# Order of the gate and value projections in the token-tile loop of the three four-head phases (mLSTM, retention, GLA), on TensorE and ScalarE

A Trainium2 kernel in raw Bass, reviewed for correctness before it was run.

## The reference

~~~python
import math
import jax, jax.numpy as jnp
from jax import lax
import numpy as np
D_MODEL = 1024
BATCH = 1
SEQ = 512
DEPTH = 2
DEC_BATCH = 1
DEC_SEQ = 64
PAST_LEN = 512
F32 = jnp.float32
CHUNK = 64
N_EVEN = (DEPTH + 1) // 2
N_ODD = DEPTH // 2
EPS = 1e-6
A_HEADS = 4
A_DK = D_MODEL // A_HEADS
A_DV = D_MODEL // A_HEADS
A_QK = A_HEADS * A_DK
A_W = A_HEADS * A_DV
B_HEADS = 4
B_DK = D_MODEL // B_HEADS
B_DV = D_MODEL // B_HEADS
B_QK = B_HEADS * B_DK
B_W = B_HEADS * B_DV
ROPE_BASE = 10000.0
C_HEADS = 4
C_DK = D_MODEL // 2 // C_HEADS
C_DV = D_MODEL // C_HEADS
C_QK = C_HEADS * C_DK
C_W = C_HEADS * C_DV
C_RANK = 16
C_TAU = 16.0
D_DK = 128
D_DV = 128
D_HEADS = D_MODEL // D_DK
D_QK = D_HEADS * D_DK
D_W = D_HEADS * D_DV
CONV_W = 4
CONV_CH = 2 * D_QK + D_W
EVEN_IN = 2 * A_QK + 2 * A_W + 2 * B_QK + B_W + A_W + B_W + 2 * A_HEADS
ODD_IN = 2 * C_QK + C_W + C_RANK + 2 * D_QK + D_W + 2 * D_HEADS + C_W + D_W
kernel_name = 'hybrid_stream_mlstm_ret_gla_gdn'
def _split(t, sizes):
    return jnp.split(t, [int(s) for s in np.cumsum(sizes)[:-1]], axis=-1)
def _heads(t, n_heads):
    return t.astype(F32).reshape(t.shape[0], t.shape[1], n_heads, -1)
def _rmsnorm(x, g):
    xf = x.astype(F32)
    return xf * lax.rsqrt(jnp.mean(xf * xf, axis=-1, keepdims=True) + EPS) * g
def _head_rmsnorm(o):
    o = o * lax.rsqrt(jnp.mean(o * o, axis=-1, keepdims=True) + EPS)
    return o.reshape(o.shape[0], o.shape[1], -1)
def _l2norm(x):
    return x * lax.rsqrt(jnp.sum(x * x, axis=-1, keepdims=True) + EPS)
def _rope(x, pos):
    half = x.shape[-1] // 2
    inv = ROPE_BASE ** (-jnp.arange(half, dtype=F32) / half)
    ang = pos[:, None] * inv[None, :]
    cos = jnp.cos(ang)[None, :, None, :]
    sin = jnp.sin(ang)[None, :, None, :]
    x1, x2 = x[..., :half], x[..., half:]
    return jnp.concatenate([x1 * cos - x2 * sin, x1 * sin + x2 * cos], axis=-1)
def _chunk_len(T):
    if T % CHUNK == 0:
        return CHUNK
    return T if T < CHUNK else math.gcd(T, CHUNK)
def _to_chunks(t, cs):
    b, T, h = t.shape[:3]
    t = t.reshape((b, T // cs, cs, h) + t.shape[3:])
    return jnp.moveaxis(t, (1, 3), (0, 2))
def _from_chunks(o):
    o = jnp.moveaxis(o, (0, 2), (1, 3))
    return o.reshape(o.shape[0], o.shape[1] * o.shape[2], o.shape[3], o.shape[4])
def _mlstm_chunked(q, k, v, i_pre, log_f, C0, n0, m0):
    T = q.shape[1]
    cs = _chunk_len(T)
    causal = jnp.tril(jnp.ones((cs, cs), dtype=bool))
    qc, kc, vc = (_to_chunks(t, cs) for t in (q, k, v))
    ic = _to_chunks(i_pre, cs)
    b = jnp.cumsum(_to_chunks(log_f, cs), axis=-1)
    dmat = jnp.where(causal, b[..., :, None] - b[..., None, :] + ic[..., None, :], -jnp.inf)
    dmax = jnp.max(dmat, axis=-1)
    qk = jnp.einsum('nbhtd,nbhsd->nbhts', qc, kc)
    g_end = b[..., -1:] - b + ic
    def step(carry, inp):
        C, n, m = carry
        q_c, k_c, v_c, b_c, d_c, dmx_c, qk_c, ge_c = inp
        inter = b_c + m[..., None]
        m_t = jnp.maximum(inter, dmx_c)
        s = qk_c * jnp.exp(d_c - m_t[..., None])
        w_inter = jnp.exp(inter - m_t)
        num = jnp.einsum('bhts,bhsv->bhtv', s, v_c) + w_inter[..., None] * jnp.einsum('bhtd,bhdv->bhtv', q_c, C)
        den = jnp.sum(s, axis=-1) + w_inter * jnp.einsum('bhtd,bhd->bht', q_c, n)
        h = num / jnp.maximum(jnp.abs(den), jnp.exp(-m_t))[..., None]
        m_new = m_t[..., -1]
        kw = k_c * jnp.exp(ge_c - m_new[..., None])[..., None]
        dec = jnp.exp(b_c[..., -1] + m - m_new)
        C = dec[..., None, None] * C + jnp.einsum('bhsd,bhsv->bhdv', kw, v_c)
        n = dec[..., None] * n + jnp.sum(kw, axis=2)
        return (C, n, m_new), h
    init = (C0.astype(F32), n0.astype(F32), m0.astype(F32))
    (C, n, m), h = lax.scan(step, init, (qc, kc, vc, b, dmat, dmax, qk, g_end))
    return _from_chunks(h), C, n, m
def _retention_chunked(q, k, v, S0):
    T = q.shape[1]
    cs = _chunk_len(T)
    lg = jnp.log(1.0 - 2.0 ** (-5.0 - jnp.arange(B_HEADS, dtype=F32)))
    t = jnp.arange(cs, dtype=F32)
    causal = jnp.tril(jnp.ones((cs, cs), dtype=bool))
    diff = jnp.maximum(t[:, None] - t[None, :], 0.0)
    dec_intra = jnp.where(causal[None], jnp.exp(diff[None] * lg[:, None, None]), 0.0)
    q_dec = jnp.exp((t + 1.0)[None, :] * lg[:, None])
    k_dec = jnp.exp((cs - 1.0 - t)[None, :] * lg[:, None])
    c_dec = jnp.exp(cs * lg)
    qc, kc, vc = (_to_chunks(x, cs) for x in (q, k, v))
    o_intra = jnp.einsum('nbhts,nbhsv->nbhtv', jnp.einsum('nbhtd,nbhsd->nbhts', qc, kc) * dec_intra, vc)
    qd = qc * q_dec[..., None]
    kd = kc * k_dec[..., None]
    def step(S, inp):
        q_c, k_c, v_c = inp
        o = jnp.einsum('bhtd,bhdv->bhtv', q_c, S)
        S = c_dec[:, None, None] * S + jnp.einsum('bhsd,bhsv->bhdv', k_c, v_c)
        return S, o
    S, o_inter = lax.scan(step, S0.astype(F32), (qd, kd, vc))
    return _from_chunks(o_intra + o_inter), S
def _gla_chunked(q, k, v, log_a, S0):
    T = q.shape[1]
    cs = _chunk_len(T)
    causal = jnp.tril(jnp.ones((cs, cs), dtype=bool))
    qc, kc, vc = (_to_chunks(x, cs) for x in (q, k, v))
    b = jnp.cumsum(_to_chunks(log_a, cs), axis=3)
    q_t = qc * jnp.exp(b)
    k_t = kc * jnp.exp(-b)
    s = jnp.where(causal, jnp.einsum('nbhtd,nbhsd->nbhts', q_t, k_t), 0.0)
    o_intra = jnp.einsum('nbhts,nbhsv->nbhtv', s, vc)
    b_last = b[..., -1:, :]
    k_end = kc * jnp.exp(b_last - b)
    a_end = jnp.exp(b_last[..., 0, :])
    def step(S, inp):
        q_c, k_c, v_c, a_c = inp
        o = jnp.einsum('bhtd,bhdv->bhtv', q_c, S)
        S = a_c[..., None] * S + jnp.einsum('bhsd,bhsv->bhdv', k_c, v_c)
        return S, o
    S, o_inter = lax.scan(step, S0.astype(F32), (q_t, k_end, vc, a_end))
    return _from_chunks(o_intra + o_inter), S
def _gdn_chunked(q, k, v, g, beta, S0):
    T = q.shape[1]
    cs = _chunk_len(T)
    dv = v.shape[-1]
    causal = jnp.tril(jnp.ones((cs, cs), dtype=bool))
    strict = jnp.tril(jnp.ones((cs, cs), dtype=bool), -1)
    qc, kc, vc = (_to_chunks(x, cs) for x in (q, k, v))
    G = jnp.cumsum(_to_chunks(g, cs), axis=-1)
    bc = _to_chunks(beta, cs)[..., None]
    gam = jnp.exp(jnp.where(causal, G[..., :, None] - G[..., None, :], -jnp.inf))
    kb = kc * bc
    a_mat = jnp.where(strict, jnp.einsum('nbhtd,nbhsd->nbhts', kb, kc) * gam, 0.0)
    eye = jnp.eye(cs, dtype=F32)
    rhs = jnp.concatenate([vc * bc, kb * jnp.exp(G)[..., None]], axis=-1)
    sol = lax.linalg.triangular_solve(a_mat + eye, rhs, left_side=True, lower=True, unit_diagonal=True)
    u0, w = sol[..., :dv], sol[..., dv:]
    attn = jnp.einsum('nbhtd,nbhsd->nbhts', qc, kc) * gam
    qg = qc * jnp.exp(G)[..., None]
    kg = kc * jnp.exp(G[..., -1:] - G)[..., None]
    g_last = jnp.exp(G[..., -1])
    def step(S, inp):
        u0_c, w_c, qg_c, at_c, kg_c, gl_c = inp
        u = u0_c - jnp.einsum('bhtd,bhdv->bhtv', w_c, S)
        o = jnp.einsum('bhtd,bhdv->bhtv', qg_c, S) + jnp.einsum('bhts,bhsv->bhtv', at_c, u)
        S = gl_c[..., None, None] * S + jnp.einsum('bhsd,bhsv->bhdv', kg_c, u)
        return S, o
    S, o = lax.scan(step, S0.astype(F32), (u0, w, qg, attn, kg, g_last))
    return _from_chunks(o), S
def _even_mixer(h, pos, w_in, b_if, g_head, w_out, C0, n0, m0, S0):
    sizes = [A_QK, A_QK, A_W, A_W, B_QK, B_QK, B_W, A_W, B_W, 2 * A_HEADS]
    qa, ka, va, oa, qb, kb, vb, za, zb, gif = _split(h @ w_in, sizes)
    gif = gif.astype(F32) + b_if
    i_pre = gif[..., :A_HEADS]
    log_f = jax.nn.log_sigmoid(gif[..., A_HEADS:])
    ha, C, n, m = _mlstm_chunked(_heads(qa, A_HEADS), _heads(ka, A_HEADS) * A_DK ** -0.5,
                                 _heads(va, A_HEADS), i_pre, log_f, C0, n0, m0)
    ha = ha * jax.nn.sigmoid(_heads(oa, A_HEADS))
    qr = _rope(_heads(qb, B_HEADS), pos) * B_DK ** -0.5
    kr = _rope(_heads(kb, B_HEADS), pos)
    hb, S = _retention_chunked(qr, kr, _heads(vb, B_HEADS), S0)
    o = jnp.concatenate([_head_rmsnorm(ha), _head_rmsnorm(hb)], axis=-1) * g_head
    z = jax.nn.silu(jnp.concatenate([za, zb], axis=-1).astype(F32))
    return (o * z) @ w_out, C, n, m, S
def _odd_mixer(h, w_in, w_a2, b_a2, conv_w, a_log, dt_bias, g_head, w_out, Sg0, Sd0, buf0):
    bsz, T, _ = h.shape
    sizes = [C_QK, C_QK, C_W, C_RANK, D_QK, D_QK, D_W, D_HEADS, D_HEADS, C_W, D_W]
    qc, kc, vc, a1, qd, kd, vd, ad, bd, zc, zd = _split(h @ w_in, sizes)
    log_a = jax.nn.log_sigmoid(a1.astype(F32) @ w_a2 + b_a2) / C_TAU
    hc, Sg = _gla_chunked(_heads(qc, C_HEADS) * C_DK ** -0.5, _heads(kc, C_HEADS), _heads(vc, C_HEADS),
                          log_a.reshape(bsz, T, C_HEADS, C_DK), Sg0)
    qkv = jnp.concatenate([qd, kd, vd], axis=-1).astype(F32)
    full = jnp.concatenate([buf0.astype(F32), qkv], axis=1)
    conv = sum(full[:, j:j + T] * conv_w[j] for j in range(CONV_W))
    qd, kd, vd = _split(jax.nn.silu(conv), [D_QK, D_QK, D_W])
    qd = _l2norm(_heads(qd, D_HEADS)) * D_DK ** -0.5
    kd = _l2norm(_heads(kd, D_HEADS))
    g = -jnp.exp(a_log) * jax.nn.softplus(ad.astype(F32) + dt_bias)
    beta = jax.nn.sigmoid(bd.astype(F32))
    hd, Sd = _gdn_chunked(qd, kd, _heads(vd, D_HEADS), g, beta, Sd0)
    o = jnp.concatenate([_head_rmsnorm(hc), _head_rmsnorm(hd)], axis=-1) * g_head
    z = jax.nn.silu(jnp.concatenate([zc, zd], axis=-1).astype(F32))
    return (o * z) @ w_out, Sg, Sd, full[:, T:]
def _trunk(x, c, pos, st_C, st_n, st_m, st_ret, st_gla, st_gdn, st_conv,
           w_ada, b_ada, g_pre, g_post, w_in_even, b_if_even, g_head_even, w_out_even,
           w_in_odd, w_a2, b_a2, conv_w, a_log, dt_bias, g_head_odd, w_out_odd):
    nC, nn_, nm, nret, ngla, ngdn, nconv = [], [], [], [], [], [], []
    cs = jax.nn.silu(c.astype(F32))
    for l in range(DEPTH):
        mod = cs @ w_ada[l] + b_ada[l]
        shift, scale, gate = jnp.split(mod[:, None, :], 3, axis=-1)
        h = _rmsnorm(x, g_pre[l]) * (1.0 + scale) + shift
        j = l // 2
        if l % 2 == 0:
            y, C, n, m, S = _even_mixer(h, pos, w_in_even[j], b_if_even[j], g_head_even[j], w_out_even[j],
                                        st_C[j], st_n[j], st_m[j], st_ret[j])
            nC.append(C); nn_.append(n); nm.append(m); nret.append(S)
        else:
            y, Sg, Sd, buf = _odd_mixer(h, w_in_odd[j], w_a2[j], b_a2[j], conv_w[j], a_log[j], dt_bias[j],
                                        g_head_odd[j], w_out_odd[j], st_gla[j], st_gdn[j], st_conv[j])
            ngla.append(Sg); ngdn.append(Sd); nconv.append(buf)
        x = (x + gate * _rmsnorm(y, g_post[l])).astype(x.dtype)
    return (x, jnp.stack(nC), jnp.stack(nn_), jnp.stack(nm), jnp.stack(nret),
            jnp.stack(ngla), jnp.stack(ngdn), jnp.stack(nconv))
def setup_inputs(seed: int = 0) -> dict:
    key = jax.random.key(seed)
    ks = jax.random.split(key, 32)
    def nrm(i, shape, s):
        return jax.random.normal(ks[i], shape, F32) * s
    dt = jnp.exp(jax.random.uniform(ks[25], (N_ODD, D_HEADS), F32, minval=math.log(1e-3), maxval=math.log(1e-1)))
    return {
        'x_prompt': nrm(0, (BATCH, SEQ, D_MODEL), 1.0),
        'x_sample': nrm(1, (DEC_BATCH, DEC_SEQ, D_MODEL), 1.0),
        'c_prompt': nrm(2, (BATCH, D_MODEL), 1.0),
        'c_sample': nrm(3, (DEC_BATCH, D_MODEL), 1.0),
        'state_mlstm_C': nrm(4, (N_EVEN, DEC_BATCH, A_HEADS, A_DK, A_DV), 0.3),
        'state_mlstm_n': nrm(5, (N_EVEN, DEC_BATCH, A_HEADS, A_DK), 0.3),
        'state_mlstm_m': nrm(6, (N_EVEN, DEC_BATCH, A_HEADS), 1.0),
        'state_ret': nrm(7, (N_EVEN, DEC_BATCH, B_HEADS, B_DK, B_DV), 1.0),
        'state_gla': nrm(8, (N_ODD, DEC_BATCH, C_HEADS, C_DK, C_DV), 1.0),
        'state_gdn': nrm(9, (N_ODD, DEC_BATCH, D_HEADS, D_DK, D_DV), 0.3),
        'cache_gdn_conv': nrm(10, (N_ODD, DEC_BATCH, CONV_W - 1, CONV_CH), 1.0),
        'w_ada': nrm(11, (DEPTH, D_MODEL, 3 * D_MODEL), D_MODEL ** -0.5),
        'b_ada': nrm(12, (DEPTH, 3 * D_MODEL), 0.02),
        'g_pre': 1.0 + nrm(13, (DEPTH, D_MODEL), 0.02),
        'g_post': 1.0 + nrm(14, (DEPTH, D_MODEL), 0.02),
        'w_in_even': nrm(15, (N_EVEN, D_MODEL, EVEN_IN), D_MODEL ** -0.5),
        'b_if_even': jnp.concatenate([nrm(16, (N_EVEN, A_HEADS), 0.1),
                                      jnp.linspace(3.0, 6.0, A_HEADS, dtype=F32)[None, :] + nrm(17, (N_EVEN, A_HEADS), 0.1)], axis=-1),
        'g_head_even': 1.0 + nrm(18, (N_EVEN, A_W + B_W), 0.02),
        'w_out_even': nrm(19, (N_EVEN, A_W + B_W, D_MODEL), (A_W + B_W) ** -0.5),
        'w_in_odd': nrm(20, (N_ODD, D_MODEL, ODD_IN), D_MODEL ** -0.5),
        'w_a2': nrm(21, (N_ODD, C_RANK, C_QK), C_RANK ** -0.5),
        'b_a2': nrm(22, (N_ODD, C_QK), 0.1),
        'conv_w': nrm(23, (N_ODD, CONV_W, CONV_CH), CONV_W ** -0.5),
        'a_log': jnp.log(jax.random.uniform(ks[24], (N_ODD, D_HEADS), F32, minval=1.0, maxval=16.0)),
        'dt_bias': dt + jnp.log(-jnp.expm1(-dt)),
        'g_head_odd': 1.0 + nrm(26, (N_ODD, C_W + D_W), 0.02),
        'w_out_odd': nrm(27, (N_ODD, C_W + D_W, D_MODEL), (C_W + D_W) ** -0.5),
    }
def reference(x_prompt, x_sample, c_prompt, c_sample, state_mlstm_C, state_mlstm_n, state_mlstm_m,
              state_ret, state_gla, state_gdn, cache_gdn_conv, w_ada, b_ada, g_pre, g_post,
              w_in_even, b_if_even, g_head_even, w_out_even, w_in_odd, w_a2, b_a2, conv_w,
              a_log, dt_bias, g_head_odd, w_out_odd):
    bp = x_prompt.shape[0]
    pos_p = jnp.arange(x_prompt.shape[1], dtype=F32)
    pos_s = PAST_LEN + jnp.arange(x_sample.shape[1], dtype=F32)
    z_C = jnp.zeros((N_EVEN, bp, A_HEADS, A_DK, A_DV), F32)
    z_n = jnp.zeros((N_EVEN, bp, A_HEADS, A_DK), F32)
    z_m = jnp.zeros((N_EVEN, bp, A_HEADS), F32)
    z_ret = jnp.zeros((N_EVEN, bp, B_HEADS, B_DK, B_DV), F32)
    z_gla = jnp.zeros((N_ODD, bp, C_HEADS, C_DK, C_DV), F32)
    z_gdn = jnp.zeros((N_ODD, bp, D_HEADS, D_DK, D_DV), F32)
    z_conv = jnp.zeros((N_ODD, bp, CONV_W - 1, CONV_CH), F32)
    y_p, pC, pn, pm, pret, pgla, pgdn, pconv = _trunk(
        x_prompt, c_prompt, pos_p, z_C, z_n, z_m, z_ret, z_gla, z_gdn, z_conv,
        w_ada, b_ada, g_pre, g_post, w_in_even, b_if_even, g_head_even, w_out_even,
        w_in_odd, w_a2, b_a2, conv_w, a_log, dt_bias, g_head_odd, w_out_odd)
    y_s, sC, sn, sm, sret, sgla, sgdn, sconv = _trunk(
        x_sample, c_sample, pos_s, state_mlstm_C, state_mlstm_n, state_mlstm_m, state_ret,
        state_gla, state_gdn, cache_gdn_conv,
        w_ada, b_ada, g_pre, g_post, w_in_even, b_if_even, g_head_even, w_out_even,
        w_in_odd, w_a2, b_a2, conv_w, a_log, dt_bias, g_head_odd, w_out_odd)
    return (y_p, y_s, pC, pn, pm, pret, pgla, pgdn, pconv, sC, sn, sm, sret, sgla, sgdn, sconv)
_drawn_inputs = setup_inputs
def setup_inputs(seed=0):
    import zlib
    import numpy as np
    out = dict(_drawn_inputs(seed))
    spreads = {}
    factors = {'g_post': 3.704, 'g_head_even': 3.633, 'g_head_odd': 6.45}
    for name, (base, spread) in spreads.items():
        noise = np.random.default_rng([zlib.crc32(name.encode()), seed]).standard_normal(out[name].shape)
        drawn = base * np.exp(spread * noise) if base else spread * noise
        out[name] = __import__('jax').numpy.asarray(drawn.astype(out[name].dtype))
    for name, factor in factors.items():
        out[name] = (out[name] * factor).astype(out[name].dtype)
    return out
~~~

## The kernel before

This version passed the check below.

Parts that the change does not touch are left out, as marked.

~~~python
from contextlib import ExitStack
import numpy as np
import concourse.bass as bass
from concourse import mybir
F32 = mybir.dt.float32
F32R = mybir.dt.float32r
U32 = mybir.dt.uint32
ACT = mybir.ActivationFunctionType
ALU = mybir.AluOpType
AX = mybir.AxisListType
P = 128
D = 1024
KT = D // P
SEQ, DEC = 512, 64
TOK = SEQ + DEC
HALF = TOK // 2
PT = SEQ // P
T = PT + 1
EPS = 1e-6
NEG = -1e30
EVEN_H, GLA_H, GDN_H = 4, 4, 8
RANK = 16
LEVELS = (1, 2, 4, 8, 16, 32, 64)
COND = [0] * PT + [1]
# ... lines 25 to 71 left out
class Phase:
# ... lines 73 to 82 left out
    def sb(self, name, shape, dt=F32):
        return self.ctx.enter_context(self.nc.sbuf_tensor(f"{self.name}_{name}", shape, dt))
    def counter(self, name, per=1, lead=1):
        first = self.first * lead
        s = Signal(self.nc.alloc_semaphore(f"{self.name}_{name}"), per, first)
# ... lines 88 to 100 left out
def setup(nc, M, IN, OUT):
    with Phase(nc, "setup") as ph:
# ... lines 103 to 114 left out
        vec_copied = ph.counter("vec_copied", 2)
        tanh_done = ph.counter("tanh_done")
        cs_half = ph.counter("silu_c_half")
        cs_ready = ph.counter("silu_c_ready")
# ... lines 119 to 124 left out
        PS = M["ps"]
        with nc.Block() as block:
# ... lines 127 to 175 left out
            def _(act):
                act.wait_ge(*vec_copied.done(0, 1))
                act.activation(tc[:], M["vec"][:, 0:16], ACT.Tanh, scale=0.5).then_inc(tanh_done.sem, 1)
            @block.vector
            def _(dve):
                dve.wait_ge(*vec_psum.done(0, 0))
                dve.tensor_copy(M["vec"][:], PS[7][:, 0:68]).then_inc(vec_copied.sem, 1)
                dve.tensor_copy(M["conv"][:], PS[7][:, 128:224]).then_inc(vec_copied.sem, 1)
                dve.wait_ge(*tanh_done.done(0, 0))
                dve.scalar_tensor_tensor(tc[:], tc[:], 1.0, M["vec"][:, 0:16], ALU.add, ALU.mult).then_inc(cs_half.sem, 1)
                dve.wait_ge(*cs_half.done(0, 0))
# ... lines 187 to 205 left out
def norm_steps(ph, M, l):
    S = {n: ph.counter(n, k) for n, k in (("sq", T), ("mean", T), ("rstd", T), ("xn", T), ("xT_psum", 2 * T),
                                         ("hT_act", T), ("hT_dve", T))}
    PS = M["ps"]
# ... lines 210 to 212 left out
    def act_steps(act):
# ... lines 214 to 218 left out
        for t in range(T):
            act.wait_ge(*S["xT_psum"].done(0, 2 * t))
            for k in range(4):
                last = act.activation(M["hT"][:, k, cols(t)], PS[2 * (t % 2)][:, k * P:k * P + rows(t)], ACT.Identity,
                                      bias=M["modT"][:, l, k, COND[t]:COND[t] + 1],
                                      scale=M["modT"][:, l, KT + k, COND[t]:COND[t] + 1])
            last.then_inc(S["hT_act"].sem, 1)
    def pool_steps(pool):
        for t in range(T):
            R = rows(t)
# ... lines 229 to 232 left out
    def dve_steps(dve):
        def scale(t):
            R = rows(t)
# ... lines 236 to 238 left out
            dve.tensor_scalar(xn[0:R, t % 2, :], M["x"][0:R, t, :], rs[0:R, t:t + 1], None, ALU.mult).then_inc(S["xn"].sem, 1)
        scale(0)
        for t in range(T):
            if t + 1 < T:
                scale(t + 1)
            dve.wait_ge(*S["xT_psum"].done(0, 2 * t + 1))
            for k in range(4, KT):
# ... lines 246 to 249 left out
    def pe_steps(pe):
        for t in range(T):
            R = rows(t)
# ... lines 253 to 282 left out
def log_sigmoid(act, dve, x, a, b, out, S, turn=0):
# ... lines 284 to 289 left out
    act.wait_ge(*S["abs"].done(turn, 0))
    act.activation(b, a, ACT.Exp, scale=-1.0).then_inc(S["exp"].sem, 1)
    act.wait_ge(*S["plus"].done(turn, 0))
    act.activation(a, b, ACT.Ln).then_inc(S["log"].sem, 1)
FIRST_TILES = {"mlstm": ("w_in_even", (0, P)), "retention": ("w_in_even", (4 * D, 4 * D + P)), "gla": ("w_in_odd", (0, 512)),
# ... lines 295 to 308 left out
def even_gates(nc, M, IN, OUT):
    with Phase(nc, "even_gates") as ph:
# ... lines 311 to 314 left out
        H = EVEN_H
# ... lines 316 to 326 left out
        wl = sig("w_gates_loaded", 16 * 6)
        proj, copied = sig("gates_psum", 2), sig("gates_copied", 4)
        S = {n: sig("ls_" + n) for n in ("abs", "exp", "plus", "log")}
        lk = sig("vector_step")
# ... lines 331 to 334 left out
        PS = M["ps"]
# ... lines 336 to 430 left out
def heads(nc, M, IN, OUT, kind):
    H, DV = 4, 256
    DT = {"A": 2, "B": 2, "C": 1}[kind]
    NV = DV + 1 if kind == "A" else DV
    NG = 2 * DV if kind == "A" else DV
    CT = 2 * DT
    NA = 2 if kind == "C" else 0
    NP = NA + 2 * CT
# ... lines 439 to 447 left out
    QS = (P if kind == "C" else DV) ** -0.5
    PS = M["ps"]
    with Phase(nc, {"A": "mlstm", "B": "retention", "C": "gla"}[kind], first=1) as ph:
# ... lines 451 to 453 left out
        qkh, qkl = (sb(n, [P, 2, KT, P], F32R) for n in ("w_qk_high", "w_qk_low"))
        vh, vl = (sb(n, [P, KT, NG + DV], F32R) for n in ("w_v_high", "w_v_low"))
        qk = sb("qkT", [P, CT, TOK]) if kind == "B" else M["gT"][:, 8:8 + CT, :]
        v = sb("v", [P, NV])
        th = sb("tanh", [P, NG])
        zs = sb("z_silu", [P, DV])
        sT = sb("scores", [P, P])
# ... lines 461 to 484 left out
        NC = (NG + DV) // P
# ... lines 486 to 492 left out
        filled = sig("filled")
        (gates_psum, tanh_done, gates_used, v_psum, v_copied, scores_psum, scores_ready, kw_ready,
         nums_psum, intra_copied, state_psum, state_ready, squared, mean_ready, rstd_ready, g_ready, gT_psum,
         gT_copied) = (sig(n, T) for n in (
             "gates_psum", "tanh_done", "gates_used", "v_psum", "v_copied", "scores_psum",
             "scores_ready", "kw_ready", "nums_psum", "intra_copied", "state_psum", "state_ready", "squared",
             "mean_ready", "rstd_ready", "g_ready", "gT_psum", "gT_copied"))
        num_ready = sig("num_ready", PT)
        if kind == "A":
            den, hg_ready = sig("den_step", 4 * T), sig("h_gated_ready", T)
        NL = {"A": 0, "B": 11, "C": 5}[kind]
        lk = sig("vector_step", NL)
# ... lines 505 to 528 left out
        def low_v(dve, h, c):
            if c < 2:
                dve.wait_ge(*v_psum.before(h, 0))
            dve.wait_ge(*v_high.done(h, c))
            dve.tensor_tensor(vl[:, :, c * P:(c + 1) * P], rv[:, c % 2], vh[:, :, c * P:(c + 1) * P].bitcast(F32), ALU.subtract
                              ).then_inc(v_low.sem, 1)
        nc.all_engine_barrier()
        with nc.Block() as block:
            @block.sync
            def _(sp):
                def load_qk(h, ct):
                    c0 = q0 + ct * P if ct < DT else k0 + (ct - DT) * P
                    sp.dma_start(rqk[:, ct % 2], w_in[:, :, bass.ds(h * (DT * P) + c0, P)]).then_inc(wql[ct % 2].sem, 16)
                def turn(h, ahead):
                    if kind == "C":
                        sp.wait_ge(*qk_psum.before(h, 0))
                        sp.dma_start(wa[:], IN["w_a2"][0][:, bass.ds(h * P, P)]).then_inc(wal.sem, 16)
                    for ct in range(2, CT):
                        sp.wait_ge(*qk_low.done(h, ct - 2))
                        load_qk(h, ct)
                    for c in range(NC):
                        c0 = (gates0 + [v0])[c // 2] + c % 2 * P
                        sp.wait_ge(*(v_low.done(h, c - 2) if c >= 2 else v_low.before(h, 0)))
                        sp.dma_start(rv[:, c % 2], w_in[:, :, bass.ds(h * DV + c0, P)]).then_inc(wvl[c % 2].sem, 16)
                    if ahead is not None:
                        for ct in range(2):
                            sp.wait_ge(*qk_low.done(h, CT - 2 + ct))
                            load_qk(ahead, ct)
                for ct in range(2):
                    sp.sem_inc(wql[ct].sem, 16)
                with sp.Fori(0, H - 1) as h:
                    turn(h, h + 1)
                turn(H - 1, None)
                sp.wait_ge(*qk_low.done(H - 1, CT - 1))
                sp.wait_ge(*v_low.done(H - 1, NC - 1))
                first.start(sp)
                first.finish(sp)
                sp.wait_ge(*p_st.before(H, 0))
                sp.wait_ge(*s_st.before(H, 0))
            @block.gpsimd
            def _(pool):
                with pool.Fori(0, H) as h:
                    for t in range(T):
                        R = rows(t)
                        pool.wait_ge(*squared.done(h, t))
                        pool.sem_inc(M.passed, 1)
                        pool.tensor_scalar(sm[0:R, 4:5], sm[0:R, 3:4], ms_scale, EPS, ALU.mult, ALU.add).then_inc(mean_ready.sem, 1)
                        pool.wait_ge(*mean_ready.done(h, t))
                        pool.tensor_tensor(sm[0:R, 5:6], sm[0:R, 4:5], M.c("half", R), ALU.pow).then_inc(rstd_ready.sem, 1)
            @block.tensor
            def _(pe):
                def turn_g(h, t):
                    pe.wait_ge(*g_ready.done(h, t))
                    pe.wait_ge(*gT_copied.before(h, t))
                    pe.sem_inc(M.passed, 1)
                    R = rows(t)
                    for d in range(2):
                        last = pe.transpose(PS[7][:, d * P:d * P + R], g[0:R, d * P:(d + 1) * P], M.c("ident", R, R))
                    last.then_inc(gT_psum.sem, 1)
                def turn(h, previous):
                    pe.wait_ge(*state_ready.before(h, 0))
                    if kind == "C":
                        pe.wait_ge(*wal.done(h, 15))
                        for n in range(2):
                            pe.wait_ge(*qk_copied.before(h, 0))
                            pe.matmul(PS[n][:, 0:HALF], wa[:], M["a1T"][:, n * HALF:(n + 1) * HALF],
                                      start=True, stop=True).then_inc(qk_psum.sem, 1)
                        if previous is not None:
                            turn_g(previous, T - 1)
                    for ct in range(CT):
                        pe.wait_ge(*qk_low.done(h, ct))
                        for half in range(2):
                            n = NA + 2 * ct + half
                            pe.wait_ge(*(qk_copied.done(h, n - 2) if n >= 2 else qk_copied.before(h, 0)))
                            to = slice(half * HALF, (half + 1) * HALF)
                            for k in range(KT):
                                last = split_matmul(pe, PS[half][:, 0:HALF], (qkh[:, ct % 2, k, :], qkl[:, ct % 2, k, :]),
                                                    (M["hT_high"][:, k, to], M["hT_low"][:, k, to]), k == 0, k == KT - 1)
                            last.then_inc(qk_psum.sem, 1)
                        if kind != "C" and ct == 0 and previous is not None:
                            turn_g(previous, T - 1)
                    def project(t, c0, n, out):
                        for k in range(KT):
                            last = split_matmul(pe, out, (M["hT_high"][:, k, cols(t)], M["hT_low"][:, k, cols(t)]),
                                                (vh[:, k, c0:c0 + n], vl[:, k, c0:c0 + n]), k == 0, k == KT - 1)
                        return last
                    def project_v(t):
                        pe.wait_ge(*v_copied.before(h, t))
                        project(t, NG, DV, PS[3][0:rows(t), 0:DV]).then_inc(v_psum.sem, 1)
                    for t in range(T):
                        R, cs = rows(t), cols(t)
                        if t == 0:
                            pe.wait_ge(*v_low.done(h, NG // P - 1))
                        pe.wait_ge(*gates_used.before(h, t))
                        project(t, 0, NG, PS[2][0:R, 0:NG]).then_inc(gates_psum.sem, 1)
                        if t == 0:
                            pe.wait_ge(*v_low.done(h, NC - 1))
                            project_v(t)
                            pe.wait_ge(*(qk_copied.done(h, NP - 1) if kind == "A" else qk_ready.done(h, 0)))
                        pe.wait_ge(*kw_ready.before(h, t))
                        matmul_chain(pe, PS[4][0:R, 0:R], [(qk[:, DT + d, cs], qk[:, d, cs]) for d in range(DT)])
                        for d in range(DT):
                            last = pe.transpose(PS[4][0:R, (d + 1) * P:(d + 2) * P], qk[:, DT + d, cs], M.c("ident", P, P))
                        last.then_inc(scores_psum.sem, 1)
                        if t:
                            project_v(t)
                        if t and kind != "C":
                            pe.wait_ge(*num_ready.before(h, t - 1))
                            pe.wait_ge(*(sl.done(h, sl.per - 1) if t == PT else state_ready.before(h, t)))
                            matmul_chain(pe, PS[5][0:R, 0:NV], [(qk[:, d, cs], St[t // PT][:, d, :]) for d in range(DT)])
                        pe.wait_ge(*scores_ready.done(h, t))
                        pe.wait_ge(*v_copied.done(h, t))
                        pe.wait_ge(*intra_copied.before(h, t))
                        pairs = [(sT[0:R, 0:R], v[0:R, :])]
                        if t and kind == "C":
                            pe.wait_ge(*sc_ready.done(h, t - 1))
                            pairs.append((qk[:, 0, cs], Sc[:]))
                        pe.sem_inc(M.passed, 1)
                        matmul_chain(pe, PS[6][0:R, 0:NV], pairs).then_inc(nums_psum.sem, 1)
                        pe.wait_ge(*kw_ready.done(h, t))
                        pe.wait_ge(*(nS_ready if kind == "C" else state_ready).before(h, t))
                        pe.sem_inc(M.passed, 1)
                        for d in range(DT):
                            last = pe.matmul(PS[d][:, 0:NV], kw[0:R, d * P:(d + 1) * P], v[0:R, :], start=True, stop=True)
                        last.then_inc(state_psum.sem, 1)
                        if t:
                            turn_g(h, t - 1)
                turn(0, None)
                with pe.Fori(1, H) as h:
                    turn(h, h - 1)
                turn_g(H - 1, T - 1)
            @block.scalar
            def _(act):
                def turn(h, ahead):
                    for n in range(NP):
                        ct, half = (n - NA) // 2, n % 2
                        act.wait_ge(*qk_psum.done(h, n))
                        to = slice(half * HALF, (half + 1) * HALF)
                        if n < NA:
                            act.sem_inc(M.passed, 1)
                            act.activation(la[:, to], PS[half][:, 0:HALF], ACT.Identity, bias=M["vec"][:, bass.ds(h + 64, 1)]
                                           ).then_inc(qk_copied.sem, 1)
                            if n == NA - 1:
                                log_sigmoid(act, None, None, lb[:], lc[:], None, Lg, h)
                        else:
                            scale = QS if (ct >= DT) == (kind == "A") else 1.0
                            act.activation((qk if kind == "A" else raw)[:, ct, to], PS[half][:, 0:HALF], ACT.Copy,
                                           scale=scale).then_inc(qk_copied.sem, 1)
                        if kind == "C" and n == NA + 1:
                            act.wait_ge(*shifted.done(h, 0))
                            act.activation(lb[:], la[:], ACT.Exp).then_inc(exps.sem, 1)
                            act.activation(lc[:], la[:], ACT.Exp, scale=-1.0).then_inc(exps.sem, 1)
                            act.activation(eend[:], ends[:], ACT.Exp).then_inc(exps.sem, 1)
                        if half == 1 and 2 <= ct + 2 < CT:
                            high_qk(act, h, ct + 2)
                        for c in range(NC):
                            if after[c] == n:
                                high_v(act, h, c)
                        if n == NP - 2:
                            act.wait_ge(*s_st.before(h, 0))
                            src = S_in[bass.ds(h, 1)].rearrange("a (d p) v -> p (a d) v", p=P)
                            act.dma_start(St[1][:, :, 0:DV], src).then_inc(sl.sem, 16)
                            if kind == "A":
                                n_in = IN["state_mlstm_n"][0, 0][bass.ds(h, 1)].rearrange("a (d p b) -> p (a d) b", p=P, b=1)
                                act.dma_start(St[1][:, :, DV:NV], n_in, allow_slow_non_contiguous=True).then_inc(sl.sem, 16)
                    for t in range(T):
                        R = rows(t)
                        if kind == "A":
                            act.wait_ge(*logit_ready.done(h, t))
                            act.activation(E[0:R, 0:R], arg[0:R, 0:R], ACT.Exp).then_inc(decay_ready.sem, 1)
                        act.wait_ge(*gates_psum.done(h, t))
                        act.wait_ge(*(hg_ready if kind == "A" else gates_used).before(h, t))
                        act.activation(th[0:R, :], PS[2][0:R, 0:NG], ACT.Tanh, scale=0.5).then_inc(tanh_done.sem, 1)
                        act.wait_ge(*v_psum.done(h, t))
                        act.wait_ge(*state_psum.before(h, t))
                        act.activation(v[0:R, 0:DV], PS[3][0:R, 0:DV], ACT.Copy).then_inc(v_copied.sem, 1)
                        act.wait_ge(*nums_psum.done(h, t))
                        act.wait_ge(*g_ready.before(h, t))
                        act.activation(num_a[0:R, :], PS[6][0:R, 0:NV], ACT.Copy).then_inc(intra_copied.sem, 1)
                        if kind == "A":
                            act.wait_ge(*hg_ready.done(h, t))
                        elif kind == "B" and t:
                            act.wait_ge(*num_ready.done(h, t - 1))
                        else:
                            act.wait_ge(*intra_copied.done(h, t))
                        src = hg if kind == "A" else (num if kind == "B" and t else num_a)
                        act.activation(sq[0:R, :], src[0:R, 0:DV], ACT.Square, accum_out=sm[0:R, 3:4]).then_inc(squared.sem, 1)
                        if t in (1, 2):
                            high_qk(act, ahead, t - 1)
                        if t >= PT - 1:
                            i = t - PT + 1
                            act.wait_ge(*state_ready.done(h, t))
                            st = (p_st, s_st)[i]
                            act.dma_start((pS, sS)[i][bass.ds(h, 1)].rearrange("a (d p) v -> p (a d) v", p=P),
                                           St[i][:, :, 0:DV]).then_inc(st.sem, 16)
                            if kind == "A":
                                n_out = OUT[("pn", "sn")[i]][0, 0][bass.ds(h, 1)].rearrange("a (d p b) -> p (a d) b", p=P, b=1)
                                act.dma_start(n_out, St[i][:, :, DV:NV], allow_slow_non_contiguous=True).then_inc(st.sem, 16)
                for ct in range(2):
                    high_qk(act, 0, ct)
                with act.Fori(0, H - 1) as h:
                    turn(h, h + 1)
                turn(H - 1, None)
            @block.vector
            def _(dve):
                if kind == "A":
                    dve.memset(v[:, DV:NV], 1.0).then_inc(filled.sem, 1)
                if kind == "C":
                    dve.memset(sT[:], 0.0).then_inc(filled.sem, 1)
                    dve.wait_ge(*filled.done(0, 0))
                def turn(h, ahead):
                    link = Link(dve, lk, h)
                    if kind == "A":
                        for n in range(NP):
                            for c in range(NC):
                                if after[c] == n:
                                    low_v(dve, h, c)
                            if n in (1, 3):
                                low_qk(dve, h, n // 2 + 2)
                    elif kind == "B":
                        for i in range(2):
                            if i == 0:
                                low_v(dve, h, 0)
                                low_qk(dve, h, 2)
                                low_v(dve, h, 1)
                                low_qk(dve, h, 3)
                            else:
                                low_v(dve, h, 2)
                                low_v(dve, h, 3)
                            dve.wait_ge(*qk_copied.done(h, 4 * i + 3))
                            x1, x2 = raw[:, 2 * i, :], raw[:, 2 * i + 1, :]
                            for a, b, out, op in ((x1, x2, 0, ALU.subtract), (x2, x1, 1, ALU.add)):
                                link(dve.tensor_tensor(ra[:], a, M.c("cos"), ALU.mult))
                                link(dve.tensor_tensor(rb[:], b, M.c("sin"), ALU.mult))
                                last = dve.tensor_tensor(qk[:, 2 * i + out, :], ra[:], rb[:], op)
                                if (i, out) == (1, 1):
                                    last.then_inc(qk_ready.sem, 1)
                                else:
                                    link(last)
                    elif kind == "C":
                        dve.wait_ge(*qk_copied.done(h, NA - 1))
                        link(log_sigmoid(None, dve, la[:], lb[:], lc[:], la[:], Lg, h))
                        low_v(dve, h, 0)
                        link(dve.tensor_scalar(la[:], la[:], 1.0 / 16.0, None, ALU.mult))
                        low_v(dve, h, 1)
                        for t in range(T):
                            last = dve.tensor_tensor_scan(bT[:, cols(t)], M.c("ones")[:, 0:rows(t)], la[:, cols(t)], 0.0,
                                                          ALU.mult, ALU.add)
                        link(last)
                        for t in range(T):
                            mid = t * P + rows(t) // 2 - 1
                            end = t * P + rows(t) - 1
                            dve.tensor_copy(ends[:, 0, t:t + 1], bT[:, mid:mid + 1])
                            dve.tensor_copy(ends[:, 2, t:t + 1], bT[:, end:end + 1])
                            last = dve.tensor_scalar(ends[:, 1, t:t + 1], bT[:, end:end + 1], bT[:, mid:mid + 1], None, ALU.subtract)
                        link(last)
                        for t in range(T):
                            last = dve.tensor_scalar(la[:, cols(t)], bT[:, cols(t)], ends[:, 0, t:t + 1], None, ALU.subtract)
                        last.then_inc(shifted.sem, 1)
                        dve.wait_ge(*exps.done(h, 2))
                        dve.wait_ge(*qk_copied.done(h, NA + 1))
                        link(dve.tensor_tensor(qk[:, 0, :], raw[:, 0, :], lb[:], ALU.mult))
                        for c in range(2, NC):
# ... lines 792 to 794 left out
                    for t in range(T):
                        R, cs = rows(t), cols(t)
                        S = St[t // PT]
# ... lines 798 to 822 left out
                        if kind == "C" and t:
                            dve.tensor_scalar(Sc[:], S[:, 0, :], eend[:, 0, t:t + 1], None, ALU.mult).then_inc(sc_ready.sem, 1)
                        dve.wait_ge(*tanh_done.done(h, t))
                        dve.wait_ge(*g_ready.before(h, t))
                        dve.scalar_tensor_tensor(zs[0:R, :], th[0:R, NG - DV:NG], 1.0, PS[2][0:R, NG - DV:NG], ALU.add, ALU.mult
                                                 ).then_inc(gates_used.sem, 1)
                        dve.wait_ge(*state_psum.done(h, t))
                        if kind == "C":
# ... lines 831 to 855 left out
                        if kind == "A":
# ... lines 857 to 864 left out
                            dve.wait_ge(*den.done(h, 4 * t + 3))
                            dve.scalar_tensor_tensor(hg[0:R, :], th[0:R, 0:DV], 1.0, hg[0:R, :], ALU.add, ALU.mult).then_inc(hg_ready.sem, 1)
                            fin = hg
                        else:
                            fin = n_src
                        dve.wait_ge(*rstd_ready.done(h, t))
                        dve.wait_ge(*gates_used.done(h, t))
                        dve.wait_ge(*gT_psum.before(h, t))
                        dve.scalar_tensor_tensor(g[0:R, :], fin[0:R, 0:DV], sm[0:R, 5:6], zs[0:R, :], ALU.mult, ALU.mult
# ... lines 874 to 889 left out
def odd_gates(nc, M, IN, OUT):
    with Phase(nc, "odd_gates") as ph:
        M["hT"] = ph.sb("hT", [P, KT, TOK])
        act_norm, pool_norm, dve_norm, pe_norm, norm_signals = norm_steps(ph, M, 1)
        H = GDN_H
# ... lines 895 to 904 left out
        wl = sig("w_gates_loaded", 16 * 6)
        proj, copied = sig("gates_psum", 3), sig("gates_copied", 6)
        S = {n: sig("ls_" + n) for n in ("abs", "exp", "plus", "log")}
        lk = sig("vector_step")
# ... lines 909 to 914 left out
        PS = M["ps"]
        rows_g = M["grow"]
        with nc.Block() as block:
# ... lines 918 to 949 left out
            def _(act):
# ... lines 951 to 955 left out
                for i in range(3):
                    act.wait_ge(*proj.done(0, 0))
                    for half in range(2):
                        to = slice(half * HALF, (half + 1) * HALF)
                        src = PS[4 + half][32 * i:32 * i + 32]
                        if i == 1:
                            act.activation(gi[:, 0, to], src[0:H, 0:HALF], ACT.Identity, bias=ndt[:], scale=-1.0).then_inc(copied.sem, 1)
                        else:
                            n = (RANK, 0, H)[i]
# ... lines 965 to 1005 left out
def gdn_heads(nc, M, IN, OUT):
    H = GDN_H
    NL = len(LEVELS) - 1
    W = 3 + SEQ + 3 + DEC
    C = W - 3
    S0 = SEQ + 3
    PS = M["ps"]
    w_in = IN["w_in_odd"][0].rearrange("(k p) n -> p k n", p=P)
    sec = [2 * D + RANK + i * D for i in range(3)] + [6 * D + RANK + 2 * H]
    TB = (4, 6, 2, 3, 5)
    GB = (7, 4)
    def conv_cols(t):
        return slice(t * P, (t + 1) * P) if t < PT else slice(S0, S0 + DEC)
    with Phase(nc, "gdn", first=1) as ph:
# ... lines 1020 to 1030 left out
        E = sb("E", [P, 2, TOK])
        gsel = E[0:H]
        AT, atT = sb("AT", [P, TOK]), sb("attnT", [P, TOK])
        XX, Q = sb("X_and_XT", [P, 2, TOK]), sb("Q", [P, TOK])
        X, XT = XX[:, 0, :], XX[:, 1, :]
        wN = Q
        ML = sb("A_level", [P, 2, TOK])
# ... lines 1038 to 1071 left out
        def X_bank(i, t):
            return (PS[3 + t // 2][:, (2 * i + t % 2) * P:(2 * i + t % 2 + 1) * P] if t < PT
                    else PS[5][0:DEC, i * DEC:(i + 1) * DEC])
        def project(pe, h, a, b):
            for i in range(a, b) if h is not None else ():
                n, k = divmod(i, KT)
# ... lines 1078 to 1121 left out
        def tanh_conv(act, h, ct):
# ... lines 1123 to 1125 left out
            if ct == 0:
                act.wait_ge(*s["ss_ready"].before(h, 0))
            act.activation(thc[:, ct, :], cv[:, ct, :], ACT.Tanh, scale=0.5).then_inc(s["tanh_conv"].sem, 1)
        def tanh_z(act, h):
            if h is None:
                return
            act.wait_ge(*s["proj_copied"].done(h, 7))
            act.activation(tz, zr, ACT.Tanh, scale=0.5).then_inc(s["tanh_z"].sem, 1)
        def convolve(dve, h, ct, j0=0, j1=4):
            if h is None:
# ... lines 1136 to 1178 left out
        def pe_turn(pe, h, ahead, previous):
# ... lines 1180 to 1203 left out
            last.then_inc(s["G_psum"].sem, 1)
            project(pe, ahead, 0, 16)
            pe.wait_ge(*s["tok_copied"].done(h, T - 1))
            pe.wait_ge(*s["kq_norm"].done(h, 0))
            pe.sem_inc(M.passed, 1)
            for i, x in enumerate((kn, qn)):
                for t in range(T):
                    R = rows(t)
                    out = PS[2 + i][:, t * P:(t + 1) * P] if t < PT else PS[5][:, i * DEC:(i + 1) * DEC]
                    last = pe.transpose(out, x[0:R, t, :], M.c("ident", R, R))
            last.then_inc(s["kq_psum"].sem, 1)
            project(pe, ahead, 16, 18)
            pe.wait_ge(*s["kq_copied"].done(h, 0))
            for i, x in enumerate((kT, qT)):
                for t in range(T):
                    last = pe.matmul(bank((2 + i, i * DEC), t), kT[:, cols(t)], x[:, cols(t)], start=True, stop=True)
            last.then_inc(s["kk_psum"].sem, 1)
            project(pe, ahead, 18, 26)
            pe.wait_ge(*s["XT1_ready"].done(h, 0))
            pe.wait_ge(*s["attn_ready"].done(h, 0))
# ... lines 1224 to 1226 left out
            last.then_inc(s["X1_psum"].sem, 1)
            project(pe, ahead, 26, 28)
            pe.wait_ge(*s["X1_copied"].done(h, 0))
            for n in range(NL):
                pe.wait_ge(*s["level_ready"].done(h, n))
                for i in range(2):
# ... lines 1233 to 1236 left out
                    last.then_inc(s["Q_psum"].sem, 1)
                project(pe, ahead, *((28 + 5 * n, 30 + 5 * n) if n < 4 else (40 + 2 * n, 41 + 2 * n)))
                for i in range(2):
                    pe.wait_ge(*s["Q_copied"].done(h, 2 * n + i))
# ... lines 1241 to 1244 left out
                    last.then_inc(s["XX_psum"].sem, 1)
                project(pe, ahead, *((30 + 5 * n, 33 + 5 * n) if n < 4 else (41 + 2 * n, 42 + 2 * n)))
            pe.wait_ge(*s["X_ready"].done(h, 2 * NL - 1))
            pe.wait_ge(*s["kv_scaled"].done(h, 0))
            for t in range(T):
                R = rows(t)
# ... lines 1251 to 1253 left out
            for t in range(T):
                R, S = rows(t), St[t // PT]
# ... lines 1256 to 1264 left out
                matmul_chain(pe, PS[6][0:R, 0:P], pairs).then_inc(s["u_psum"].sem, 1)
                project(pe, ahead, *((52, 55), (55, 58), (58, 60), (60, 62), (62, 64))[t])
                pe.wait_ge(*s["o_copied"].before(h, t))
                if t:
# ... lines 1269 to 1276 left out
        def act_turn(act, h, ahead, second):
            for t in range(T):
                R = rows(t)
# ... lines 1280 to 1322 left out
            act.wait_ge(*s["w_psum"].done(h, 0))
            act.activation(wN[:, 0:SEQ], PS[2][:, :], ACT.Copy, scale=-1.0)
            act.activation(wN[:, SEQ:TOK], PS[5][:, 0:DEC], ACT.Copy, scale=-1.0).then_inc(s["w_copied"].sem, 1)
            for t in range(T):
                R = rows(t)
# ... lines 1328 to 1346 left out
        def dve_turn(dve, h, ahead, second):
# ... lines 1348 to 1355 left out
            for i, name in ((1, "neg_strict"), (0, "neg_causal")):
                for t in range(T):
                    R = rows(t)
# ... lines 1359 to 1414 left out
            for t in range(T):
                R, S = rows(t), St[t // PT]
# ... lines 1417 to 1447 left out
        def pool_turn(pool, h):
# ... lines 1449 to 1454 left out
            for n in range(NL):
# ... lines 1456 to 1458 left out
                for t in range(T if n < NL - 1 else PT):
                    R = rows(t)
                    last = pool.tensor_tensor(tiles(ML[:, n % 2, :], t), tiles(AT, t), lev[0:R, 0:R], ALU.mult)
                last.then_inc(s["level_ready"].sem, 1)
            for t in range(T):
                R = rows(t)
# ... lines 1465 to 1470 left out
        with nc.Block() as block:
# ... lines 1472 to 1496 left out
            def _(pe):
                project(pe, 0, 0, 8 * KT)
                pe_turn(pe, 0, 1, None)
                with pe.Fori(1, H - 1) as h:
# ... lines 1501 to 1549 left out
def output(nc, M, IN, OUT, l):
    K = 16
    TURNS = D // (2 * P)
    with Phase(nc, f"output{l}", first=1) as ph:
# ... lines 1554 to 1575 left out
        PS = M["ps"]
        X_P, X_S = (IN["x_prompt"], IN["x_sample"]) if l == 0 else (OUT["y_p"], OUT["y_s"])
        w_src = IN[("w_out_even", "w_out_odd")[l]][0].rearrange("(k p) n -> p k n", p=P)
        nc.all_engine_barrier()
        with nc.Block() as block:
# ... lines 1581 to 1657 left out
            def _(act):
# ... lines 1659 to 1667 left out
                def squares(p, j):
                    act.wait_ge(*tok_psum.done(p, j))
                    act.wait_ge(*squared.before(p, j))
                    for t in range(T):
                        R = rows(t)
# ... lines 1673 to 1704 left out
            def _(dve):
# ... lines 1706 to 1747 left out
                for t in range(T):
                    R = rows(t)
# ... lines 1750 to 1755 left out
def build(nc, IN, OUT, at):
    with ExitStack() as ctx:
        def sb(name, shape):
            return ctx.enter_context(nc.sbuf_tensor(name, shape, F32))
        M = Memory()
        M.at = at
        M.passed = ctx.enter_context(nc.semaphore("passed"))
        M.const_loaded = ctx.enter_context(nc.semaphore("const_loaded"))
# ... lines 1764 to 1768 left out
        M["ps"] = [ctx.enter_context(nc.psum_tensor(f"bank{i}", [P, 512], F32)) for i in range(8)]
        setup(nc, M, IN, OUT)
        with ExitStack() as layer:
            for name in ("hT_high", "hT_low"):
                M[name] = layer.enter_context(nc.sbuf_tensor(name, [P, KT, TOK], F32R))
            for name, shape in (("negM", [P, EVEN_H, TOK]), ("ucol", [P, T, EVEN_H]), ("mcols", [P, 4, T, EVEN_H])):
                M[name] = layer.enter_context(nc.sbuf_tensor(name, shape, F32))
# ... lines 1776 to 1779 left out
        with ExitStack() as layer:
            for name in ("hT_high", "hT_low"):
                M[name] = layer.enter_context(nc.sbuf_tensor(name + "1", [P, KT, TOK], F32R))
            for name, shape in (("a1T", [RANK, TOK]), ("grow", [GDN_H, 2, TOK]), ("Gcol", [P, T, GDN_H]), ("gcols", [P, 5, T, GDN_H]),
                                ("cacheT", [P, 72])):
                M[name] = layer.enter_context(nc.sbuf_tensor(name, shape, F32))
# ... lines 1786 to 1789 left out
_OUTS = [("y_p", (1, SEQ, D)), ("y_s", (1, DEC, D))] + [
# ... lines 1791 to 1793 left out
_INS = ["x_prompt", "x_sample", "c_prompt", "c_sample", "state_mlstm_C", "state_mlstm_n", "state_mlstm_m", "state_ret",
        "state_gla", "state_gdn", "cache_gdn_conv", "w_ada", "b_ada", "g_pre", "g_post", "w_in_even", "b_if_even",
        "g_head_even", "w_out_even", "w_in_odd", "w_a2", "b_a2", "conv_w", "a_log", "dt_bias", "g_head_odd", "w_out_odd"]
def kernel(**inputs):
# ... lines 1798 to 1804 left out
    for name, a in arrays.items():
        IN[name[3:]] = nc.dram_tensor(name, a.shape, F32, kind="ExternalInput").ap()
    for name, shape in _OUTS:
        OUT[name] = nc.dram_tensor("out_" + name, shape, F32, kind="ExternalOutput").ap()
# ... lines 1809 to 1812 left out
~~~

## The change

For every token tile after the first, the value projection now goes ahead of the scores and the gate projection follows them. Values therefore reach SBUF sooner, and the wide gate matmul fills the time in which VectorE turns raw scores into weights. ScalarE mirrors this order: it copies the values first and takes the gates' tanh afterwards. The first tile keeps gates before values, because the weight columns arrive in that order.

~~~diff
--- before.py
+++ after.py
@@ -611,28 +611,32 @@
                         for k in range(KT):
                             last = split_matmul(pe, out, (M["hT_high"][:, k, cols(t)], M["hT_low"][:, k, cols(t)]),
                                                 (vh[:, k, c0:c0 + n], vl[:, k, c0:c0 + n]), k == 0, k == KT - 1)
                         return last
+                    def project_gates(t):
+                        pe.wait_ge(*gates_used.before(h, t))
+                        project(t, 0, NG, PS[2][0:rows(t), 0:NG]).then_inc(gates_psum.sem, 1)
                     def project_v(t):
                         pe.wait_ge(*v_copied.before(h, t))
                         project(t, NG, DV, PS[3][0:rows(t), 0:DV]).then_inc(v_psum.sem, 1)
                     for t in range(T):
                         R, cs = rows(t), cols(t)
                         if t == 0:
                             pe.wait_ge(*v_low.done(h, NG // P - 1))
-                        pe.wait_ge(*gates_used.before(h, t))
-                        project(t, 0, NG, PS[2][0:R, 0:NG]).then_inc(gates_psum.sem, 1)
                         if t == 0:
+                            project_gates(t)
                             pe.wait_ge(*v_low.done(h, NC - 1))
+                            project_v(t)
+                        else:
                             project_v(t)
                             pe.wait_ge(*(qk_copied.done(h, NP - 1) if kind == "A" else qk_ready.done(h, 0)))
                         pe.wait_ge(*kw_ready.before(h, t))
                         matmul_chain(pe, PS[4][0:R, 0:R], [(qk[:, DT + d, cs], qk[:, d, cs]) for d in range(DT)])
                         for d in range(DT):
                             last = pe.transpose(PS[4][0:R, (d + 1) * P:(d + 2) * P], qk[:, DT + d, cs], M.c("ident", P, P))
                         last.then_inc(scores_psum.sem, 1)
                         if t:
-                            project_v(t)
+                            project_gates(t)
                         if t and kind != "C":
                             pe.wait_ge(*num_ready.before(h, t - 1))
                             pe.wait_ge(*(sl.done(h, sl.per - 1) if t == PT else state_ready.before(h, t)))
                             matmul_chain(pe, PS[5][0:R, 0:NV], [(qk[:, d, cs], St[t // PT][:, d, :]) for d in range(DT)])
@@ -695,14 +699,19 @@
                         R = rows(t)
                         if kind == "A":
                             act.wait_ge(*logit_ready.done(h, t))
                             act.activation(E[0:R, 0:R], arg[0:R, 0:R], ACT.Exp).then_inc(decay_ready.sem, 1)
-                        act.wait_ge(*gates_psum.done(h, t))
-                        act.wait_ge(*(hg_ready if kind == "A" else gates_used).before(h, t))
-                        act.activation(th[0:R, :], PS[2][0:R, 0:NG], ACT.Tanh, scale=0.5).then_inc(tanh_done.sem, 1)
+                        def tanh_gates():
+                            act.wait_ge(*gates_psum.done(h, t))
+                            act.wait_ge(*(hg_ready if kind == "A" else gates_used).before(h, t))
+                            act.activation(th[0:R, :], PS[2][0:R, 0:NG], ACT.Tanh, scale=0.5).then_inc(tanh_done.sem, 1)
+                        if t == 0:
+                            tanh_gates()
                         act.wait_ge(*v_psum.done(h, t))
                         act.wait_ge(*state_psum.before(h, t))
                         act.activation(v[0:R, 0:DV], PS[3][0:R, 0:DV], ACT.Copy).then_inc(v_copied.sem, 1)
+                        if t:
+                            tanh_gates()
                         act.wait_ge(*nums_psum.done(h, t))
                         act.wait_ge(*g_ready.before(h, t))
                         act.activation(num_a[0:R, :], PS[6][0:R, 0:NV], ACT.Copy).then_inc(intra_copied.sem, 1)
                         if kind == "A":
~~~

## The check

The check is the build for the chip, then a run in the instruction-level simulator with its race detector on. The run must end, and the outputs must be finite and agree with the reference within bounds. The ways it can end:

A. it passes
B. a data race: two accesses to the same memory (SBUF, PSUM or DRAM) that nothing orders, a PSUM bank conflict among them
C. a semaphore race: a wait that different increments can meet, or an increment or clear that is not ordered with a wait and can change what the wait sees
D. deadlock or hang: instructions wait on each other for ever, whether the build finds the cycle, the simulator stops, or the run times out
E. NaN or inf turns up in an output or on the way
F. wrong values: finite, but they differ from the reference by more than the check allows
G. a read of memory that was never written or still holds another tile's data, or an access out of bounds
H. the build refuses the kernel: no space, an operand or instruction that the hardware rules do not allow, or a check of the builder such as low-precision accumulation
I. the chip stops the program with an error

## The review, before the run

**Least trusted place: the wait on `qk` before the scores.**

In the old loop, `pe.wait_ge(*(qk_copied.done(h, NP - 1) if kind == "A" else qk_ready.done(h, 0)))` stood in the `if t == 0:` block, after `project_v(t)`. One wait at tile 0 covered all five tiles of a head. The new text puts `else:` and a second `project_v(t)` ahead of that line, so the wait now belongs to `t > 0`.

At t = 0 TensorE now runs `project_gates(0)`, waits `v_low.done(h, NC - 1)`, and runs `project_v(0)`. It then waits `kw_ready.before(h, 0)`, which concerns the previous use of `kw`. Next come `matmul_chain(pe, PS[4][0:R, 0:R], [(qk[:, DT + d, cs], qk[:, d, cs]) ...])` and the transposes of `qk[:, DT + d, cs]`.

**Can another wait stand in for it?**

- Kind B: VectorE writes `qk` by `dve.tensor_tensor(qk[:, 2 * i + out, :], ra[:], rb[:], op)`.
  - For i = 1 (the keys), its order is `low_v(dve, h, 2)`, `low_v(dve, h, 3)`, the wait on `qk_copied.done(h, 7)`, then six `tensor_tensor` calls.
  - NC is 4, so `v_low.done(h, 3)` fires before any of those six. TensorE's last wait on VectorE therefore comes before both key writes.
  - By the Trainium skill's VectorE page, an fp32 `tensor_tensor` over N = 576 takes about (576+151)/0.96 ≈ 757 ns. The rotation of the keys lasts about 4.5 µs, against one value projection on TensorE.
  - `gates_used.before`, `v_copied.before` and `kw_ready.before` at t = 0 all point to the previous head. Nothing orders the write before the read.
- Kind C: `qk_ready` is likewise the only signal seen for the finished `qk`. The query product precedes the `range(2, NC)` section. The key side lies in lines not shown.
- Kind A: ScalarE writes `qk` under `qk_copied`. If `after[NC - 1]` is NP − 1 = 7, `high_v` for c = 5 follows the last copy, and `v_low` would order it indirectly. `after` is not shown. Even if A is saved this way, B is not.

On later heads the reverse hazard is closed: the writers' waits on `qk_psum`, directly or through `qk_copied`, and the in-order TensorE stream protect the old `qk`. The missing edge is write before read at tile 0. The wait at t = 1 comes too late.

**Checked and found safe.**

- PS[2]: `project_gates` waits `gates_used.before(h, t)`, as before. VectorE's last read of PS[2] is the instruction that raises `gates_used`.
- PS[3]: `project_v` waits `v_copied.before(h, t)`, already met in tile t − 1.
- `th`: the `hg_ready` or `gates_used` wait moved with the tanh.
- `v`: the ScalarE copy still waits `state_psum.before(h, t)`.
- Counts: `gates_psum`, `v_psum`, `tanh_done` and `v_copied` each still rise once per tile.
- Deadlock: for t > 0 TensorE emits v, scores, gates, and ScalarE consumes v then gates. VectorE needs `tanh_done` only after its score work. `gates_used(t − 1)` depends on nothing from TensorE's tile t. For kind A, `logit_ready` comes first on ScalarE, as before. No cycle.
- `tanh_gates` is called in the iteration that defines it, so its `t` and `R` are right.
- Shapes, banks and allocation are unchanged, so the build should accept it.

**What shows first.** `qkT` in retention probably lies over bytes that mLSTM's larger weight buffers wrote. Those bytes would then hold finite stale data rather than fill. The race detector should report the unordered `qk` pair before any output is compared. A read refused because the bytes still hold another tile's data, or wrong scores, are the alternatives if the detector sees less.

Chances: A 2%, B 86%, C 1%, D 2%, E 3%, F 3%, G 2%, H 1%, I 0%.

Forecast: B

## The result

The version failed with a data race.

~~~text
RaceCondition: Single-core race (core 0)
READ(retention_qkT) without proper synchronization with prior op WRITE(retention_qkT) which is DVE instruction #458, but this READ is only synchronized with DVE instructions through #455.
Prior Instruction I-4927 : DVE TensorTensor wait:S[retention_vector_step]>=R[DVE_tmp_4924] out=[dt.float32@retention_qkT_set+1152:[[2304, 128], [1, 576]]] in=[dt.float32@retention_rope_a_set:[[576, 128], [1, 576]], dt.float32@retention_rope_b_set:[[576, 128], [1, 576]]] op=AluOpType.subtract  update:S[retention_vector_step]++1
Current Instruction I-3610 :  PE Matmult wait:S[retention_kw_ready]>=1 out=[dt.float32@bank4_set:[[512, 128], [1, 128]]] in=[dt.float32@retention_qkT_set:[[2304, 128], [1, 128]], dt.float32@retention_qkT_set+1152:[[2304, 128], [1, 128]]] start_tensor_calc=True stop_tensor_calc=False tile_size=(128, 128) tile_position=(0, 0) 
~~~

## The repair

A later version passed the same check. Against the failing version:

~~~diff
--- before.py
+++ after.py
@@ -620,21 +620,21 @@
                         project(t, NG, DV, PS[3][0:rows(t), 0:DV]).then_inc(v_psum.sem, 1)
                     for t in range(T):
                         R, cs = rows(t), cols(t)
                         if t == 0:
                             pe.wait_ge(*v_low.done(h, NG // P - 1))
                         if t == 0:
                             project_gates(t)
                             pe.wait_ge(*v_low.done(h, NC - 1))
                             project_v(t)
+                            pe.wait_ge(*(qk_copied.done(h, NP - 1) if kind == "A" else qk_ready.done(h, 0)))
                         else:
                             project_v(t)
-                            pe.wait_ge(*(qk_copied.done(h, NP - 1) if kind == "A" else qk_ready.done(h, 0)))
                         pe.wait_ge(*kw_ready.before(h, t))
                         matmul_chain(pe, PS[4][0:R, 0:R], [(qk[:, DT + d, cs], qk[:, d, cs]) for d in range(DT)])
                         for d in range(DT):
                             last = pe.transpose(PS[4][0:R, (d + 1) * P:(d + 2) * P], qk[:, DT + d, cs], M.c("ident", P, P))
                         last.then_inc(scores_psum.sem, 1)
                         if t:
                             project_gates(t)
                         if t and kind != "C":
                             pe.wait_ge(*num_ready.before(h, t - 1))
~~~

## Why

**The fault.** The edit turned the `if t == 0:` block into an `if`/`else`, and the `qk` wait ended up on the wrong side:

`else:`
`project_v(t)`
`pe.wait_ge(*(qk_copied.done(h, NP - 1) if kind == "A" else qk_ready.done(h, 0)))`

Before the change that wait ran at tile 0. TensorE issues in order, so one wait covered all five tiles of a head. Now it runs at tiles 1 to 4 and is skipped at tile 0, the first tile to read `qk`.

**How the message comes about, in retention (B).** DT = 2, TOK = 576 and CT = 4, so a row of `qk` is 4 × 576 = 2304 elements. Offset 1152 = 2 × 576 is `qk[:, 2, :]`, the first half of the keys. The prior instruction is a `subtract` writing 576 elements there. In VectorE's code that is `last = dve.tensor_tensor(qk[:, 2 * i + out, :], ra[:], rb[:], op)` with i = 1, out = 0.

The current instruction is a matmul into `bank4` with `start_tensor_calc=True stop_tensor_calc=False`. It reads 128 columns at offsets 0 and 1152. Those are `qk[:, 0, 0:128]` and `qk[:, 2, 0:128]`: tile 0, d = 0, the first link of the scores chain. Its wait, `kw_ready>=1`, is an immediate, which fits the peeled `turn(0, None)`. The bodies of `before` and `done` are left out, so the head is an inference.

VectorE's order for i = 1 is `low_v(dve, h, 2)`, `low_v(dve, h, 3)`, the wait on `qk_copied`, the product into `ra`, the product into `rb`, the subtract. If the subtract is #458, the products are #457 and #456, and #455 is `low_v(dve, h, 3)`. That is exactly what TensorE's last wait on VectorE's work for this head, `pe.wait_ge(*v_low.done(h, NC - 1))` with NC = 4, has seen. This counts tensor instructions only. The subtract shows its own wait on `vector_step` inside the instruction, which fits.

The queries are not part of the reported write. Their rotation (i = 0) comes before `low_v(dve, h, 2)`, so `v_low` already covers it.

**The repair.** One line moves: the `qk` wait goes back into the `t == 0` branch, after `project_v(t)`. In B, `qk_ready` is raised by the last rotation instruction, (i, out) = (1, 1). The earlier writes go through `link`, whose waits on `vector_step` chain them, so the signal covers the subtract too. This is a real edge from the writer to the first reader. It is a cure and does not merely silence the check. Removing the wait from the `else` branch costs nothing: tiles 1 to 4 follow tile 0 on the same engine.

**Unrelated lines.** `project_gates`, its move behind the scores, and `tanh_gates` on ScalarE stay in the version that passed. They did not cause the failure.

**Not settled.** A and C lost the same wait, but the report is on neither. In A, TensorE's own waits reach only `qk_copied.done(h, 5)`. Whether `v_low` covers copies 6 and 7 depends on `after`, which is left out. In C the key product is in left-out lines. What values the failing version would have produced is also not shown.

## On a chip

Yes, it could do harm: the architecture page of the Trainium skill says that engines run independently and that unsynchronised access to the same memory is a real hazard. At tile 0 TensorE could multiply and transpose what lay in the key half of `qk` before VectorE wrote this head's rotated keys there, giving wrong results. By the code and the VectorE page's timing the window is several microseconds of key rotation, but whether TensorE arrives inside it was not run.

## The review in hindsight

The review was right, and the deciding step was to ask which branch the `qk` wait now belongs to: "so the wait now belongs to `t > 0`." It then looked for any other wait that could stand in. It found that "`v_low.done(h, 3)` fires before any of those six." The tool's pair, #458 against synchronised through #455, is that gap: the two products and the subtract come directly after `low_v(dve, h, 3)`.

It named retention as the phase that could not be saved and left mLSTM open because `after` is left out. The report does fall in retention.

One remark is weakly founded. That `qkT` "probably lies over bytes that mLSTM's larger weight buffers wrote" rests on a layout that the printed code does not give, and no run bears on it.

## What to carry to other kernels

When a loop body is split into a first-trip branch and an `else`, list every wait that stood in the first-trip block and check that each still precedes the first read it guards. A once-per-head wait covers later trips because the engine issues in order and the data is not rewritten within the head; moved to later trips, it no longer guards the first read. To see whether another semaphore covers the gap, find the last instruction of the writing engine that the reader has waited on, directly or through another engine, and count what that engine still writes after it.
